# A change to a kernel

A Trainium2 kernel in raw Bass. Each change is traced through the code before it is run; then its result is given, and at the end why.

## The inputs

From the reference program:

~~~python
D_MODEL = 1024
BATCH = 1
SEQ = 512
DEPTH = 2
CONV_CH = D_MODEL // 2
CONV_K = 3
SGU_WIDTH = D_MODEL // 2
SGU_GROUPS = 4
SGU_GROUP_CH = SGU_WIDTH // SGU_GROUPS
CHUNK = 128
ATT_HEADS = 8
HEAD_DIM = 64
ATT_WIDTH = ATT_HEADS * HEAD_DIM
Q_BLOCK = 128
N_BRANCH = 3
D_FF = ((8 * D_MODEL + 3 * 256 - 1) // (3 * 256)) * 256
IN_COLS = 3 * CONV_CH + 2 * SGU_WIDTH + 3 * ATT_WIDTH + N_BRANCH * D_MODEL
EPS = 1e-6
kernel_name = "hybrid_gated_conv_sgu_stickbreaking"
_drawn_inputs = setup_inputs
def setup_inputs(seed: int = 0) -> dict:
    key = jax.random.key(seed)
    ks = jax.random.split(key, 17)
    L, D = DEPTH, D_MODEL
    nrm = lambda k, shape, s: jax.random.normal(k, shape, jnp.float32) * s
    return {
        "x": jax.random.normal(ks[0], (BATCH, SEQ, D), jnp.float32),
        "mix_norm_g": 1.0 + nrm(ks[1], (L, D), 0.02),
        "w_in": nrm(ks[2], (L, D, IN_COLS), D ** -0.5),
        "b_gate": nrm(ks[3], (L, N_BRANCH * D), 0.02),
        "conv_w": nrm(ks[4], (L, CONV_K, CONV_CH), CONV_K ** -0.5),
        "conv_b": nrm(ks[5], (L, CONV_CH), 0.02),
        "sgu_ln_g": 1.0 + nrm(ks[6], (L, SGU_WIDTH), 0.02),
        "sgu_ln_b": nrm(ks[7], (L, SGU_WIDTH), 0.02),
        "sgu_w": nrm(ks[8], (L, SGU_GROUPS, CHUNK, CHUNK), CHUNK ** -0.5),
        "sgu_b": nrm(ks[9], (L, SGU_GROUPS, CHUNK), 0.02),
        "q_norm_g": 1.0 + nrm(ks[10], (L, HEAD_DIM), 0.02),
        "k_norm_g": 1.0 + nrm(ks[11], (L, HEAD_DIM), 0.02),
        "w_branch_out": nrm(ks[12], (L, N_BRANCH, CONV_CH, D), CONV_CH ** -0.5),
        "w_o": nrm(ks[13], (L, D, D), D ** -0.5),
        "ffn_norm_g": 1.0 + nrm(ks[14], (L, D), 0.02),
        "w_gate_up": nrm(ks[15], (L, D, 2 * D_FF), D ** -0.5),
        "w_down": nrm(ks[16], (L, D_FF, D), D_FF ** -0.5),
    }
def setup_inputs(seed=0):
    import zlib
    import numpy as np
    out = dict(_drawn_inputs(seed))
    spreads = {}
    factors = {'b_gate': 7.976,
     'conv_b': 3.722,
     'sgu_ln_g': 8.0,
     'sgu_ln_b': 8.0,
     'sgu_b': 6.004,
     'q_norm_g': 8.0,
     'k_norm_g': 8.0,
     'ffn_norm_g': 2.938}
    for name, (base, spread) in spreads.items():
        noise = np.random.default_rng([zlib.crc32(name.encode()), seed]).standard_normal(out[name].shape)
        drawn = base * np.exp(spread * noise) if base else spread * noise
        out[name] = __import__('jax').numpy.asarray(drawn.astype(out[name].dtype))
    for name, factor in factors.items():
        out[name] = (out[name] * factor).astype(out[name].dtype)
    return out
~~~

## The kernel

This version passes the check below. Parts that the changes do not touch are left out, as marked.

~~~python
from contextlib import ExitStack
import concourse.bass as bass
from concourse import mybir
P = 128
T = 512
NT = T // P
D = 1024
KD = D // P
L = 2
CH = D // 2
KC = CH // P
HD = 64
PAIRS = CH // (2 * HD)
DFF = 2816
KF = DFF // P
PARTS = [(0, 8), (8, 8), (16, 6)]
EPS = 1e-6
MASKED = -1e30
C_B, C_C, C_X, C_U, C_SV, C_Q, C_K, C_V, C_G = [CH * i for i in range(8)] + [8 * CH]
RAW = 4
AHEAD = 3
NB = 4
UP, UA, UM, UO = 10, 8 * 3 + 6, 4 * KD, KD
UF = [2 * n + KD for _, n in PARTS]
B_P, B_A, B_M, B_O = 0, UP, UP + UA, UP + UA + UM
B_F = [B_O + UO, B_O + UO + UF[0], B_O + UO + UF[0] + UF[1]]
UL = B_F[2] + UF[2]
assert UL % RAW == 0
R_GM, R_GF, R_BG, R_CW, R_CB, R_GQ, R_GK, NPAR = 0, 8, 16, 40, 52, 56, 57, 58
Z_BLOCKS = [(0, [0]), (1, [1, 3]), (2, [2])]
Z_AT = {0: 0, 1: 0, 3: 384, 2: 0}
S_AT = {0: 0, 1: 512, 3: 896, 2: 1024}
S_COLS = [(0, 512), (512, 512), (1024, 256)]
M_P, M_PAIR, M_PAIR_LAST = 5, 6, 3
M_LAYER = M_P + (PAIRS - 1) * M_PAIR + M_PAIR_LAST + 1
CHAINS = 2 + 2 * PAIRS
F32 = mybir.dt.float32
F32R = mybir.dt.float32r
ALU = mybir.AluOpType
ACT = mybir.ActivationFunctionType
class Units:
    def __init__(self, quad, off=0):
        self.quad, self.off = quad, off
    def count(self, c, credit=0):
        return self.quad * 4 + (self.off + c + 1 + credit)
    def round(self, c, step=1):
        return self.quad * step + ((self.off + c) // 4 + 1) * step
    def slot(self, c):
        return (self.off + c) % 4
def places(l):
    q = UL // 4
    return {
        "P": Units(l * q),
        "A": lambda j: Units(l * q + (B_A // 4) + j * 2, B_A % 4),
        "M": lambda m: Units(l * q + B_M // 4 + m),
        "O": lambda i: Units(l * q + B_O // 4 + i),
        "GU": lambda p, i: Units(l * q + B_F[p] // 4 + i),
        "WD": lambda p, i: Units(l * q + (B_F[p] + 2 * PARTS[p][1]) // 4 + i),
    }
def build(nc, x, mix_norm_g, w_in, b_gate, conv_w, conv_b, sgu_ln_g, sgu_ln_b, sgu_w, sgu_b,
          q_norm_g, k_norm_g, w_branch_out, w_o, ffn_norm_g, w_gate_up, w_down, out):
    ctx = ExitStack()
    with ctx:
        plan = [(nc.sbuf_base + 31) // 32 * 32]
        def sb(name, shape, dt=F32, at=None):
            size = 4
            for n in shape[1:]:
                size *= n
            if at is None:
                at = plan[0]
                plan[0] += (size + 31) // 32 * 32
            t = nc.alloc_sbuf_tensor_at(name, shape, dt, offset=at)
            offsets[name] = at
            return t
        offsets = {}
        def sem(name):
            return ctx.enter_context(nc.semaphore(name))
# ... lines 78 to 85 left out
        ident_r = sb("ident_r", [P, P], F32R)
        neg_tri = sb("neg_tri", [P, P], F32R)
        neg_ones = sb("neg_ones", [P, P], F32R)
        mask_add = sb("mask_add", [P, P], F32R)
# ... lines 90 to 106 left out
        yc_hi = sb("yc_hi", [P, KC, T], F32R)
        yc_lo = sb("yc_lo", [P, KC, T], F32R)
# ... lines 109 to 120 left out
        QT = sb("QT", [P, T])
        KT = sb("KT", [P, T])
        conv_in = sb("conv_in", [P, 2 + T])
        N0 = sb("N0", [P, T])
        N1 = sb("N1", [P, T])
# ... lines 126 to 128 left out
        q_twice = sb("q_twice", [P, 2, T], F32R)
        k_both = sb("k_both", [P, 2, T], F32R)
        q_lo = sb("q_lo", [P, T], F32R)
        v_hi = sb("v_hi", [P, NT, P], F32R)
        v_lo = sb("v_lo", [P, NT, P], F32R)
        mix_hi = sb("mix_hi", [P, NT, P], F32R)
        mix_lo = sb("mix_lo", [P, NT, P], F32R)
        t_s = sb("t_s", [P, 1280])
        s_hi = sb("s_hi", [P, 1280], F32R)
        s_lo = sb("s_lo", [P, 1280], F32R)
# ... lines 139 to 142 left out
        bank = [ctx.enter_context(nc.psum_tensor(f"bank{i}", [P, T], F32)) for i in range(NB)]
        z = [ctx.enter_context(nc.psum_tensor(f"z{i}", [P, T], F32)) for i in range(3)]
        misc = ctx.enter_context(nc.psum_tensor("misc", [P, T], F32))
# ... lines 146 to 171 left out
        misc_done = sem("misc_done")
        misc_free = sem("misc_free")
# ... lines 174 to 186 left out
        qk_nrm = sem("qk_nrm")
# ... lines 188 to 190 left out
        v_hi_ok = sem("v_hi_ok")
        v_ok = sem("v_ok")
        slab_in = sem("slab_in")
        z_done = sem("z_done")
# ... lines 195 to 199 left out
        a_exp = sem("a_exp")
        a_hi = sem("a_hi")
        a_lo = sem("a_lo")
        yc_hi_ok = sem("yc_hi_ok")
        yc_ok = sem("yc_ok")
        ya_pre = sem("ya_pre")
        ya_hi_ok = sem("ya_hi_ok")
# ... lines 207 to 229 left out
            def cols(w, l, c0, r0=0, kc=KD):
                return w[l].rearrange("(c p) n -> p c n", p=P)[:, r0:r0 + kc, bass.ds(c0, P)]
            def load(at, c, src, kc=KD):
                sp.wait_ge(unit_done, at.count(c))
                sp.dma_start(raw[at.slot(c)][:, 0:kc, :], src).then_inc(raw_full[at.slot(c)], 16)
# ... lines 235 to 263 left out
                def attention_loads(j, last):
                    at = pl["A"](j)
                    order = [C_V + P * j]
                    if not last:
                        order += [C_Q + P * (j + 1), C_K + P * (j + 1)]
                    order += [C_B + P * j, C_C + P * j, C_X + P * j, C_U + P * j, C_G + P * j]
                    for c, c0 in enumerate(order):
                        load(at, c, cols(w_in, l, c0))
# ... lines 272 to 304 left out
            def triangle(t, keep, fill, base, mult, step):
                nc.gpsimd.affine_select(out=t, in_=t, compare_op=keep, fill=fill, base=base,
                                        pattern=[[step, P]], channel_multiplier=mult)
# ... lines 308 to 316 left out
            def square_sum(nth, c):
                pool.wait_ge(x_new, nth + 1)
                dst = sq_sum if c == 0 else sq_one
                nc.gpsimd.tensor_tensor(dst, xT[:, c, :], xT[:, c, :], ALU.mult)
                pool.drain()
                if c:
                    add = nc.gpsimd.tensor_tensor(sq_sum, sq_sum, sq_one, ALU.add)
                    if c == KD - 1:
                        add.then_inc(sq_ok, 1)
                    pool.drain()
            def head_square(nth, src, n_misc=None):
                pool.wait_ge(qk_raw, nth)
                if n_misc is not None:
                    pool.wait_ge(misc_done, n_misc)
                    pool.sem_inc(passed, 1)
                nc.gpsimd.tensor_tensor(S2[:, :], src[:, :], src[:, :], ALU.mult)
                nc.gpsimd.tensor_tensor(sq_hi[:, :], src[:, :], src[:, :], ALU.mult)
                pool.drain()
                nc.gpsimd.tensor_tensor(sq_lo[:, :], S2[:, :], sq_hi[:, :].bitcast(F32), ALU.subtract
                                        ).then_inc(qk_sq, 1)
# ... lines 337 to 358 left out
        def _(pe):
            mm = nc.tensor.matmul
            def unit(at, c, his, los, dsts=None, kc=KD, k0=0, ready=None):
                wh, wl = w_hi[at.slot(c)], w_lo[at.slot(c)]
                dsts = dsts or [bank[at.slot(c)]]
                per = kc // len(dsts)
                def w_hi_passes(k):
                    if ready:
                        pe.wait_ge(ready[0], ready[1] + (k + 1))
                    dst = dsts[k // per]
                    mm(dst[:, :], wh[:, k0 + k, :], his[k], start=(k % per == 0), stop=False)
                    mm(dst[:, :], wh[:, k0 + k, :], los[k], start=False, stop=False)
                def w_lo_pass(k):
                    return mm(dsts[k // per][:, :], wl[:, k0 + k, :], his[k], start=False, stop=(k % per == per - 1))
                pe.wait_ge(bank_free[at.slot(c)], at.round(c))
                pe.wait_ge(hi_done, at.count(c))
                late = 1 if ready else 0
                for k in range(kc - late):
                    w_hi_passes(k)
                pe.wait_ge(lo_done, at.count(c))
                for k in range(kc - late):
                    last = w_lo_pass(k)
                if late:
                    w_hi_passes(kc - 1)
                    last = w_lo_pass(kc - 1)
                last.then_inc(unit_done, 1)
            xh = [xg_hi[:, k, :] for k in range(KD)]
            xl = [xg_lo[:, k, :] for k in range(KD)]
            def turn(dst, src):
                for n in range(4):
                    last = nc.tensor.transpose(dst[:, n * P:(n + 1) * P], src(n), ident[:, :])
                return last
            def four_transposes(n_misc, src, what, value):
                pe.wait_ge(what, value)
                pe.wait_ge(misc_free, n_misc + 1)
                turn(misc, src).then_inc(misc_done, 1)
            def scores(h3, j_pairs, e):
                pe.wait_ge(a_exp, h3 + 3)
                pe.wait_ge(qk_ok, j_pairs * 2 + 2)
                rows = slice(HD * e, HD * e + HD)
                for g, blocks in Z_BLOCKS:
                    for n, i in enumerate(blocks):
                        dst = z[g][:, Z_AT[i]:Z_AT[i] + T - P * i]
                        ks, qs = slice(P * i, P * i + P), slice(P * i, T)
                        mm(dst, k_both[:, e, ks], q_twice[:, e, qs], start=(n == 0), stop=False, skip_group_check=True)
                        mm(dst, k_both[rows, e, ks], q_lo[rows, qs], start=False, stop=False, skip_group_check=True)
                        last = mm(z[g][:, Z_AT[i]:Z_AT[i] + P], ident_r[:, :], mask_add[:, :],
                                  start=False, stop=True, skip_group_check=True)
                    last.then_inc(z_done, 1)
            def cumulate(h3):
                pe.wait_ge(sp_lo, h3 + 3)
                for g, blocks in Z_BLOCKS:
                    for i in blocks:
                        for i2 in range(i, NT):
                            width = T - P * i2
                            at = Z_AT[i] + P * (i2 - i)
                            w = neg_tri if i2 == i else neg_ones
                            for s in (s_hi, s_lo):
                                last = mm(z[g][:, at:at + width], w[:, :], s[:, S_AT[i2]:S_AT[i2] + width],
                                          start=False, stop=(i2 == NT - 1), skip_group_check=True)
                    last.then_inc(cum_done, 1)
            def attend(h3, n_misc, v_count):
                pe.wait_ge(a_lo, h3 + 3)
                pe.wait_ge(v_ok, v_count)
                pe.wait_ge(misc_free, n_misc + 1)
                for i in range(NT):
                    width = T - P * i
                    dst = misc[:, P * i:T]
                    a = slice(S_AT[i], S_AT[i] + width)
                    mm(dst, v_hi[:, i, :], s_hi[:, a], start=(i == 0), stop=False, skip_group_check=True)
                    mm(dst, v_hi[:, i, :], s_lo[:, a], start=False, stop=False, skip_group_check=True)
                    last = mm(dst, v_lo[:, i, :], s_hi[:, a], start=False, stop=(i == NT - 1), skip_group_check=True)
                last.then_inc(misc_done, 1)
            def head_squares(n_misc, nth):
                pe.wait_ge(qk_sq, nth)
                pe.wait_ge(misc_free, n_misc + 1)
                mm(misc[:, :], head_ones[:, :], sq_hi[:, :], start=True, stop=False)
                mm(misc[:, :], head_ones[:, :], sq_lo[:, :], start=False, stop=True).then_inc(misc_done, 1)
            def row_squares(nth):
                pe.wait_ge(sq_ok, nth)
                mm(bank_sq[:, :], neg_ones[:, :].bitcast(F32), sq_sum, start=True, stop=True).then_inc(sq_done, 1)
            def mix(n_misc, j, n_slab):
                pe.wait_ge(slab_in, n_slab)
                pe.wait_ge(misc_free, n_misc + 1)
                for n in range(NT):
                    dst = misc[:, n * P:(n + 1) * P]
                    wh = sw_hi[:, bass.ds(j, 1), :].rearrange("p a t -> p (a t)")
                    wl = sw_lo[:, bass.ds(j, 1), :].rearrange("p a t -> p (a t)")
                    mm(dst, mix_hi[:, n, :], wh, start=True, stop=False)
                    mm(dst, mix_hi[:, n, :], wl, start=False, stop=False)
                    last = mm(dst, mix_lo[:, n, :], wh, start=False, stop=True)
                last.then_inc(misc_done, 1)
# ... lines 451 to 463 left out
            with pe.Fori(0, L) as l:
# ... lines 465 to 490 left out
                def pair(j, last, m0):
                    at = pl["A"](j)
                    h3 = l * 24 + j * 6
                    pairs = l * PAIRS + j
                    scores(h3, pairs, 0)
                    unit(at, 0, xh, xl)
                    unit(at, 1, xh, xl)
                    four_transposes(m0, lambda n: N0[:, n * P:(n + 1) * P], v_raw, pairs + 1)
                    unit(at, 2, xh, xl)
                    cumulate(h3)
                    if last:
                        unit(at, 3, xh, xl)
                        attend(h3, m0 + 1, pairs + 1)
                        scores(h3 + 3, pairs, 1)
                        unit(at, 4, xh, xl)
                        mix(m0 + 2, j, (pairs + 1) * 32)
                        unit(at, 5, xh, xl)
                        return
                    head_squares(m0 + 1, l * 8 + (j * 2 + 3))
                    unit(at, 3, xh, xl)
                    attend(h3, m0 + 2, pairs + 1)
                    scores(h3 + 3, pairs, 1)
                    unit(at, 4, xh, xl)
                    head_squares(m0 + 3, l * 8 + (j * 2 + 4))
                    unit(at, 5, xh, xl)
                    mix(m0 + 4, j, (pairs + 1) * 32)
                    unit(at, 6, xh, xl)
                    cumulate(h3 + 3)
                    unit(at, 7, xh, xl)
                    attend(h3 + 3, m0 + 5, pairs + 1)
                with pe.Fori(0, PAIRS - 1) as j:
                    pair(j, False, m0 + j * M_PAIR)
                m0 = m0 + (PAIRS - 1) * M_PAIR
# ... lines 524 to 530 left out
                def merge(m, first):
# ... lines 532 to 534 left out
                        cumulate(l * 24 + 21)
                    unit(at, 1, xh, xl)
                    if first:
                        attend(l * 24 + 21, m0, (l + 1) * PAIRS)
                        pe.wait_ge(ya_ok, l * KC + KC)
                        pe.wait_ge(yb_ok, l * KC + KC)
                    pe.wait_ge(yb_bank_free, l * KD + m + 1)
                    unit(at, 2, abh, abl, [bank[at.slot(2)], bank_yb])
                    if first:
                        pe.wait_ge(yc_ok, l * 8 + 8)
                    unit(at, 3, ch, cl, kc=KC)
                merge(0, True)
# ... lines 547 to 554 left out
                def gate_up(p, i, first=False):
                    at = pl["GU"](p, i)
                    for c in range(4):
                        unit(at, c, xh, xl, ready=(xg_ok, l * (2 * KD) + KD) if first and c == 0 else None)
                        if first and c == 1:
                            row_squares(l * 2 + 2)
# ... lines 561 to 577 left out
        def _(act):
            af = nc.scalar.activation
            def split_hi(at, c, kc=KD):
                act.wait_ge(raw_full[at.slot(c)], at.round(c, 16))
                af(w_hi[at.slot(c)][:, 0:kc, :], raw[at.slot(c)][:, 0:kc, :], ACT.Copy).then_inc(hi_done, 1)
            def rms_chain(nth, src, count, freed=None):
                act.wait_ge(chain_done, nth + 1)
                op = af(N0[:, :], src[:, :], ACT.Identity, scale=1.0 / count, bias=eps[:, 0:1])
                if freed is not None:
                    op.then_inc(freed, 1)
                act.drain()
                af(N1[:, :], N0[:, :], ACT.Ln)
                act.drain()
                af(N1[:, :], N1[:, :], ACT.Exp, scale=-0.5)
                act.drain()
                af(N2, N1[:, :], ACT.Square).then_inc(chain, 1)
            def xg_round(n_new, c, gain):
                act.wait_ge(x_new, n_new)
                af(xg_hi[:, c, :], xT[:, c, :], ACT.Copy, scale=gain).then_inc(xg_hi_ok, 1)
            def q_round():
                for e in range(2):
                    own = slice(HD * e, HD * e + HD)
                    for rows in (slice(0, HD), slice(HD, P)):
                        last = af(q_twice[rows, e, :], QT[own, :], ACT.Copy)
                last.then_inc(qk_hi, 1)
            def k_round():
                for e in range(2):
                    own = slice(HD * e, HD * e + HD)
                    last = af(k_both[own, e, :], KT[own, :], ACT.Copy)
                last.then_inc(qk_hi, 1)
            def ln_exp_table():
                act.preload_act_table_set("natural_log_exp_and_others")
            def softplus_logs(h3):
                for g, (a, n) in enumerate(S_COLS):
                    act.wait_ge(z_done, h3 + (g + 1))
                    af(t_s[:, a:a + n], z[g][:, 0:n], ACT.Abs)
                act.drain()
                for g, (a, n) in enumerate(S_COLS):
                    af(t_s[:, a:a + n], t_s[:, a:a + n], ACT.Exp, scale=-1.0)
                act.drain()
                for g, (a, n) in enumerate(S_COLS):
                    af(t_s[:, a:a + n], t_s[:, a:a + n], ACT.Ln, bias=1.0).then_inc(z_ln, 1)
            def softplus_hi(h3):
                for g, (a, n) in enumerate(S_COLS):
                    act.wait_ge(sp_ok, h3 + (g + 1))
                    af(s_hi[:, a:a + n], t_s[:, a:a + n], ACT.Copy).then_inc(sp_hi, 1)
            def attention_exp(h3):
                for g, (a, n) in enumerate(S_COLS):
                    act.wait_ge(cum_done, h3 + (g + 1))
                    af(t_s[:, a:a + n], z[g][:, 0:n], ACT.Exp).then_inc(a_exp, 1)
                act.drain()
                for g, (a, n) in enumerate(S_COLS):
                    af(s_hi[:, a:a + n], t_s[:, a:a + n], ACT.Copy).then_inc(a_hi, 1)
            def yc_round(n_misc, j, e):
                rows = slice(HD * e, HD * e + HD)
                act.wait_ge(misc_done, n_misc + 1)
                af(yc_hi[rows, bass.ds(j, 1), :].rearrange("p a t -> p (a t)"), misc[rows, :], ACT.Copy).then_inc(yc_hi_ok, 1)
            def ln_round(l, n):
                act.wait_ge(ln_pre, l * NT + n + 1)
                af(yb_hi[:, :, n * P:(n + 1) * P], (S0, S1)[n % 2][:, :].rearrange("p (g c) -> p g c", g=KC),
                   ACT.Copy).then_inc(ln_hi, 1)
            act.wait_ge(consts, 1)
            start = Units(0)
            act.wait_ge(par_ok, 1)
            for c in range(KD):
                act.wait_ge(x_turned, c + 1)
                af(xg_hi[:, c, :], bank[c % NB][:, :], ACT.Copy, scale=gain0[:, c:c + 1]).then_inc(xg_hi_ok, 1)
                af(xT[:, c, :], bank[c % NB][:, :], ACT.Copy).then_inc(x_new, 1)
                if c == KD - AHEAD:
                    split_hi(start, 0)
            for c in range(1, AHEAD):
                split_hi(start, c)
            with act.Fori(0, L) as l:
# ... lines 651 to 665 left out
                def keep_tokens(c, src):
                    return af(v_tok[:, :, c * P:(c + 1) * P], src[:, :].rearrange("p (n c) -> p n c", n=NT),
                              ACT.Copy)
# ... lines 669 to 684 left out
                af(ln_t[:, :], ln_r[:, :], ACT.Square).then_inc(ln_chain, 1)
                act.wait_ge(misc_done, m0 + 3)
                rms_chain(nchain + 1, misc, HD, misc_free)
                split_hi(at, 9)
                act.wait_ge(qk_nrm, l * 8 + 1)
                q_round()
                act.wait_ge(misc_done, m0 + 4)
                rms_chain(nchain + 2, misc, HD, misc_free)
                ln_round(l, 0)
                split_hi(at, 10)
                act.wait_ge(qk_nrm, l * 8 + 2)
                k_round()
                ln_round(l, 1)
                ln_round(l, 2)
                split_hi(at, 11)
                act.wait_ge(misc_done, m0 + 5)
                af(sw_hi[:, :, :], misc[:, :].rearrange("p (g t) -> p g t", g=KC), ACT.Copy).then_inc(sw_hi_ok, 1)
                ln_round(l, 3)
                split_hi(at, 12)
                m0 = m0 + M_P
                def pair(j, last, m0):
                    at = pl["A"](j)
                    h3 = l * 24 + j * 6
                    pairs = l * PAIRS + j
                    def flat(t):
                        return t[:, bass.ds(j, 1), :].rearrange("p a t -> p (a t)")
                    def mix_slabs():
                        act.wait_ge(ln_ok, l * 4 + 4)
                        act.wait_ge(misc_done, m0 - 1)
                        for dst, src in ((mix_hi, yb_hi), (mix_lo, yb_lo)):
                            act.dma_start(dst[:, :, :].bitcast(F32),
                                          src[:, bass.ds(j, 1), :].rearrange("p a (n c) -> p (a n) c", n=NT).bitcast(F32)
                                          ).then_inc(slab_in, 16)
                    def ya_round():
                        act.wait_ge(ya_pre, pairs + 1)
                        af(flat(ya_hi), S1[:, :], ACT.Copy).then_inc(ya_hi_ok, 1)
                    def gelu_u():
                        act.wait_ge(u_raw, pairs + 1)
                        af(S2[:, :], S2[:, :], ACT.Gelu).then_inc(u_ok, 1)
                    def yb_round():
                        act.wait_ge(yb_pre, pairs + 1)
                        act.sem_inc(passed, 1)
                        af(flat(yb_hi), N0[:, :], ACT.Copy).then_inc(yb_hi_ok, 1)
                    softplus_logs(h3)
                    softplus_hi(h3)
                    split_hi(at, 3)
                    mix_slabs()
                    split_hi(at, 4)
                    act.wait_ge(misc_done, m0 + 1)
                    af(v_hi[:, :, :], misc[:, :].rearrange("p (n c) -> p n c", n=NT), ACT.Copy).then_inc(v_hi_ok, 1)
                    split_hi(at, 5)
                    attention_exp(h3)
                    if last:
                        split_hi(at, 6)
                        yc_round(m0 + 1, j, 0)
                        softplus_logs(h3 + 3)
                        split_hi(at, 7)
                        softplus_hi(h3 + 3)
                        ya_round()
                        split_hi(at, 8)
# ... lines 745 to 748 left out
                    nch = l * CHAINS + (j * 2 + 3)
                    act.wait_ge(misc_done, m0 + 2)
                    rms_chain(nch, misc, HD, misc_free)
                    split_hi(at, 6)
                    yc_round(m0 + 2, j, 0)
                    softplus_logs(h3 + 3)
                    act.wait_ge(qk_nrm, l * 8 + (j * 2 + 3))
                    q_round()
                    split_hi(at, 7)
                    softplus_hi(h3 + 3)
                    act.wait_ge(misc_done, m0 + 4)
                    rms_chain(nch + 1, misc, HD, misc_free)
                    split_hi(at, 8)
                    act.wait_ge(qk_nrm, l * 8 + (j * 2 + 4))
                    k_round()
                    ya_round()
                    split_hi(at, 9)
                    attention_exp(h3 + 3)
                    gelu_u()
                    split_hi(at, 10)
                    yb_round()
                    ln_exp_table()
                    yc_round(m0 + 5, j, 1)
                ln_exp_table()
                with act.Fori(0, PAIRS - 1) as j:
                    pair(j, False, m0 + j * M_PAIR)
# ... lines 775 to 779 left out
                def merge(m, first):
                    at = pl["M"](m)
                    nm = l * KD + m
                    def sigmoid(s, gate, bias):
                        af(s[:, :], gate, ACT.Sigmoid, bias=par[:, bass.ds(m + (R_BG + bias * KD), 1)]).then_inc(g_sig, 1)
                    split_hi(at, 3, KC)
                    if first:
# ... lines 787 to 794 left out
                    act.wait_ge(g_raw, nm * 2 + 2)
                    sigmoid(S2, S2[:, :], 2)
                    if first:
                        yc_round(m0, PAIRS - 1, 1)
                    split_hi(at, 5)
                    split_hi(at, 6)
                    act.wait_ge(merged, nm + 2)
                    af(mid_hi[:, bass.ds(m, 1), :].rearrange("p a t -> p (a t)"), N0[:, :], ACT.Copy).then_inc(mid_hi_ok, 1)
                merge(0, True)
                with act.Fori(1, KD) as m:
                    merge(m, False)
                with act.Fori(0, 2) as i:
                    for c in range(4):
                        split_hi(pl["O"](i), c + 3)
                        xg_round(l * (2 * KD) + (i * 4 + (KD + c + 1)), bass.ds(i * 4 + c, 1),
                                 par[:, bass.ds(i * 4 + (R_GF + c), 1)])
                def gate_up(p, i, first=False):
                    at = pl["GU"](p, i)
                    f0 = PARTS[p][0]
# ... lines 814 to 845 left out
        def _(dve):
            tt, ts, stt = nc.vector.tensor_tensor, nc.vector.tensor_scalar, nc.vector.scalar_tensor_tensor
            copy = nc.vector.tensor_copy
            def split_lo(at, c, kc=KD):
                dve.wait_ge(hi_done, at.count(c))
                r, h, w = raw[at.slot(c)], w_hi[at.slot(c)], w_lo[at.slot(c)]
                tt(w[:, 0:kc, :], r[:, 0:kc, :], h[:, 0:kc, :].bitcast(F32), ALU.subtract).then_inc(lo_done, 1)
            def scaled(at, c, dst):
                dve.wait_ge(unit_done, at.count(c, RAW))
                return tt(dst, bank[at.slot(c)][:, :], rstd[:, :], ALU.mult).then_inc(bank_free[at.slot(c)], 1)
            def newton(nth, dst):
                dve.wait_ge(chain, nth + 1)
                stt(N2, N0[:, :], -0.5, N2, ALU.mult, ALU.mult)
                dve.drain()
                stt(dst, N2, 1.5, N1[:, :], ALU.add, ALU.mult).then_inc(chain_done, 1)
                dve.drain()
            def softplus_sum(h3):
                for g, (a, n) in enumerate(S_COLS):
                    dve.wait_ge(z_ln, h3 + (g + 1))
                    stt(t_s[:, a:a + n], z[g][:, 0:n], 0.0, t_s[:, a:a + n], ALU.max, ALU.add).then_inc(sp_ok, 1)
            def softplus_lo(h3):
                for g, (a, n) in enumerate(S_COLS):
                    dve.wait_ge(sp_hi, h3 + (g + 1))
                    tt(s_lo[:, a:a + n], t_s[:, a:a + n], s_hi[:, a:a + n].bitcast(F32), ALU.subtract).then_inc(sp_lo, 1)
            def attention_lo(h3):
                for g, (a, n) in enumerate(S_COLS):
                    dve.wait_ge(a_hi, h3 + (g + 1))
                    tt(s_lo[:, a:a + n], t_s[:, a:a + n], s_hi[:, a:a + n].bitcast(F32), ALU.subtract).then_inc(a_lo, 1)
            def yc_rest(nth, j, e):
                rows = slice(HD * e, HD * e + HD)
                dve.wait_ge(yc_hi_ok, nth + 1)
                flat = lambda t: t[rows, bass.ds(j, 1), :].rearrange("p a t -> p (a t)")
                tt(flat(yc_lo), misc[rows, :], flat(yc_hi).bitcast(F32), ALU.subtract).then_inc(yc_ok, 1)
                dve.drain()
                dve.sem_inc(misc_free, 1)
            def head_norm(nth_chain, s, gain):
                newton(nth_chain, N1[:, :])
                stt(s[:, :], s[:, :], gain, N1[:, :], ALU.mult, ALU.mult).then_inc(qk_nrm, 1)
            def q_rest(n_qk):
                dve.wait_ge(qk_hi, n_qk)
                for e in range(2):
                    own = slice(HD * e, HD * e + HD)
                    last = tt(q_lo[own, :], QT[own, :], q_twice[own, e, :].bitcast(F32), ALU.subtract)
                last.then_inc(qk_ok, 1)
            def k_rest(n_qk):
                dve.wait_ge(qk_hi, n_qk)
                for e in range(2):
                    own, other = slice(HD * e, HD * e + HD), slice(HD * (1 - e), HD * (1 - e) + HD)
                    last = tt(k_both[other, e, :], KT[own, :], k_both[own, e, :].bitcast(F32), ALU.subtract)
                last.then_inc(qk_ok, 1)
# ... lines 896 to 930 left out
            with dve.Fori(0, L) as l:
# ... lines 932 to 935 left out
                def layer_norm(n):
                    e = (S0, S1)[n % 2]
                    if n >= 2:
                        dve.drain()
                    stt(e[:, :], v_tok[:, n, :], ln_mv[:, n, 0:1], ln_g[:, :], ALU.subtract, ALU.mult)
                    dve.drain()
                    stt(e[:, :], e[:, :], ln_rstd[:, n:n + 1], ln_b[:, :], ALU.mult, ALU.add).then_inc(ln_pre, 1)
                def layer_norm_lo(n):
                    dve.wait_ge(ln_hi, l * 4 + n + 1)
                    tt(yb_lo[:, :, n * P:(n + 1) * P], (S0, S1)[n % 2][:, :].rearrange("p (g c) -> p g c", g=KC),
                       yb_hi[:, :, n * P:(n + 1) * P].bitcast(F32), ALU.subtract).then_inc(ln_ok, 1)
# ... lines 947 to 989 left out
                scaled(at, 7, gates[:, 5, :])
                head_norm(nchain + 2, KT, par[:, R_GK:R_GK + 1])
                layer_norm(1)
                layer_norm_lo(0)
                split_lo(at, 10)
                scaled(at, 8, gates[:, 6, :])
                k_rest(l * 8 + 2)
                layer_norm(2)
                layer_norm_lo(1)
                layer_norm(3)
                split_lo(at, 11)
# ... lines 1001 to 1010 left out
                def pair(j, last, m0):
# ... lines 1012 to 1015 left out
                    def flat(t):
                        return t[:, j1, :].rearrange("p a t -> p (a t)")
                    def tap(k):
                        return par[:, bass.ds(j + (R_CW + 4 * k), 1)]
                    def convolution():
                        dve.drain()
                        tt(conv_in[:, 2:2 + T], S1[:, :], S2[:, :], ALU.mult)
                        dve.drain()
                        ts(S1[:, :], conv_in[:, 2:2 + T], tap(2), par[:, bass.ds(j + R_CB, 1)], ALU.mult, ALU.add)
                        dve.drain()
                        stt(S1[:, :], conv_in[:, 1:1 + T], tap(1), S1[:, :], ALU.mult, ALU.add)
                        dve.drain()
                        stt(S1[:, :], conv_in[:, 0:T], tap(0), S1[:, :], ALU.mult, ALU.add)
                        dve.drain()
                        tt(S1[:, :], S1[:, :], S0[:, :], ALU.mult).then_inc(ya_pre, 1)
                    def ya_rest():
                        dve.wait_ge(ya_hi_ok, pairs + 1)
                        tt(flat(ya_lo), S1[:, :], flat(ya_hi).bitcast(F32), ALU.subtract).then_inc(ya_ok, 1)
                    def yb_rest():
                        dve.wait_ge(yb_hi_ok, pairs + 1)
                        tt(flat(yb_lo), N0[:, :], flat(yb_hi).bitcast(F32), ALU.subtract).then_inc(yb_ok, 1)
                    def v_rest():
                        dve.wait_ge(v_hi_ok, pairs + 1)
                        tt(v_lo[:, :, :], misc[:, :].rearrange("p (n c) -> p n c", n=NT), v_hi[:, :, :].bitcast(F32),
                           ALU.subtract).then_inc(v_ok, 1)
                        dve.drain()
                        dve.sem_inc(misc_free, 1)
                    softplus_sum(h3)
                    softplus_lo(h3)
                    scaled(at, 0, N0[:, :])
                    dve.drain()
                    dve.sem_inc(v_raw, 1)
                    split_lo(at, 3)
                    if last:
                        scaled(at, 1, S0[:, :])
                        split_lo(at, 4)
# ... lines 1052 to 1054 left out
                        attention_lo(h3)
                        scaled(at, 3, S2[:, :])
                        split_lo(at, 6)
                        yc_rest(l * 8 + j * 2, j, 0)
                        softplus_sum(h3 + 3)
                        convolution()
                        softplus_lo(h3 + 3)
                        scaled(at, 4, S2[:, :])
# ... lines 1063 to 1083 left out
                    head_norm(nch, QT, par[:, R_GQ:R_GQ + 1])
                    scaled(at, 3, S0[:, :])
                    split_lo(at, 6)
                    yc_rest(l * 8 + j * 2, j, 0)
                    softplus_sum(h3 + 3)
                    q_rest(l * 8 + (j * 2 + 3))
                    scaled(at, 4, S1[:, :])
                    split_lo(at, 7)
# ... lines 1092 to 1098 left out
                    scaled(at, 6, S2[:, :])
                    dve.drain()
                    dve.sem_inc(u_raw, 1)
                    ya_rest()
                    split_lo(at, 9)
                    attention_lo(h3 + 3)
                    scaled(at, 7, flat(gates))
                    with_u(pairs)
                    split_lo(at, 10)
                    yb_rest()
                    yc_rest(l * 8 + (j * 2 + 1), j, 1)
                def mixed(n_misc, j1):
                    dve.wait_ge(misc_done, n_misc + 1)
                    b = sgu_bias[:, j1, :].broadcast_to([P, NT, P])
                    tt(N0[:, :].rearrange("p (n t) -> p n t", n=NT), misc[:, :].rearrange("p (n t) -> p n t", n=NT),
                       b, ALU.add).then_inc(misc_free, 1)
                def with_u(pairs):
                    dve.drain()
                    dve.wait_ge(u_ok, pairs + 1)
                    tt(N0[:, :], N0[:, :], S2[:, :], ALU.mult).then_inc(yb_pre, 1)
                with dve.Fori(0, PAIRS - 1) as j:
                    pair(j, False, m0 + j * M_PAIR)
# ... lines 1121 to 1123 left out
                def merge(m, first):
# ... lines 1125 to 1135 left out
                    dve.drain()
                    dve.sem_inc(g_raw, 1)
                    if first:
                        yc_rest(l * 8 + 7, PAIRS - 1, 1)
                    else:
                        split_lo(at, 4)
                    dve.wait_ge(g_sig, nm * 3 + 2)
                    dve.wait_ge(unit_done, at.count(2, RAW))
                    tt(N0[:, :], bank[at.slot(2)][:, :], S0[:, :], ALU.mult).then_inc(bank_free[at.slot(2)], 1)
                    tt(N1[:, :], bank_yb[:, :], S1[:, :], ALU.mult).then_inc(yb_bank_free, 1)
                    dve.drain()
                    tt(N0[:, :], N0[:, :], N1[:, :], ALU.add)
# ... lines 1148 to 1150 left out
                    dve.wait_ge(unit_done, at.count(3, RAW))
                    tt(N1[:, :], bank[at.slot(3)][:, :], S2[:, :], ALU.mult).then_inc(bank_free[at.slot(3)], 1)
                    dve.drain()
                    tt(N0[:, :], N0[:, :], N1[:, :], ALU.add).then_inc(merged, 1)
                    dve.wait_ge(mid_hi_ok, l * (KD + KF) + m + 1)
                    tt(mid_lo[:, m1, :].rearrange("p a t -> p (a t)"), N0[:, :],
# ... lines 1157 to 1161 left out
                def renew(at, c, i, prep, gain_row=0, news=0):
                    dve.wait_ge(unit_done, at.count(c, RAW))
                    xc = bass.ds(i * 4 + c, 1)
                    xs = xT[:, xc, :].rearrange("p a t -> p (a t)")
                    tt(xs, xs, bank[at.slot(c)][:, :], ALU.add).then_inc(bank_free[at.slot(c)], 1)
                    if prep:
                        dve.drain()
                        dve.sem_inc(x_new, 1)
                        dve.wait_ge(xg_hi_ok, news + (i * 4 + (c + 1)))
                        stt(xg_lo[:, xc, :].rearrange("p a t -> p (a t)"), xs, par[:, bass.ds(i * 4 + (gain_row + c), 1)],
                            xg_hi[:, xc, :].rearrange("p a t -> p (a t)").bitcast(F32), ALU.mult, ALU.subtract
                            ).then_inc(xg_ok, 1)
# ... lines 1174 to 1217 left out
def kernel(**inputs):
# ... lines 1219 to 1225 left out
    for name in names:
        a = np.ascontiguousarray(inputs[name])
        arrays[f"in_{name}"] = a
        args.append(nc.dram_tensor(f"in_{name}", a.shape, mybir.dt.from_np(a.dtype), kind="ExternalInput").ap())
    out = nc.dram_tensor("out_x", (1, T, D), F32, kind="ExternalOutput").ap()
# ... lines 1231 to 1234 left out
~~~

## The check

Each version is built for the chip and then run in the instruction-level simulator with its race detector on. The run must end, and the outputs must be finite and agree with the reference within bounds. A version can fail by a data race, a semaphore race, a deadlock, NaN or inf, wrong values, a read of memory that it has not written, or a refusal by the build. The simulator fills memory that was never written with NaN and refuses most reads of bytes that still belong to an earlier tile.

## Change 1, to the kernel above

~~~diff
--- before.py
+++ after.py
@@ -129,8 +129,7 @@
         q_twice = sb("q_twice", [P, 2, T], F32R)
         k_both = sb("k_both", [P, 2, T], F32R)
         q_lo = sb("q_lo", [P, T], F32R)
-        v_hi = sb("v_hi", [P, NT, P], F32R)
-        v_lo = sb("v_lo", [P, NT, P], F32R)
+        v_both = sb("v_both", [P, NT * 2, 2, HD], F32R)
         mix_hi = sb("mix_hi", [P, NT, P], F32R)
         mix_lo = sb("mix_lo", [P, NT, P], F32R)
         t_s = sb("t_s", [P, 1280])
@@ -200,6 +199,8 @@
         a_exp = sem("a_exp")
         a_hi = sem("a_hi")
         a_lo = sem("a_lo")
+        yc_half_ok = sem("yc_half_ok")
+        yc_sum = sem("yc_sum")
         yc_hi_ok = sem("yc_hi_ok")
         yc_ok = sem("yc_ok")
         ya_pre = sem("ya_pre")
@@ -402,9 +403,10 @@
                         ks, qs = slice(P * i, P * i + P), slice(P * i, T)
                         mm(dst, k_both[:, e, ks], q_twice[:, e, qs], start=(n == 0), stop=False, skip_group_check=True)
                         mm(dst, k_both[rows, e, ks], q_lo[rows, qs], start=False, stop=False, skip_group_check=True)
-                        last = mm(z[g][:, Z_AT[i]:Z_AT[i] + P], ident_r[:, :], mask_add[:, :],
-                                  start=False, stop=True, skip_group_check=True)
-                    last.then_inc(z_done, 1)
+                    first = [Z_AT[i] // P for i in blocks]
+                    dst = z[g][:, :].rearrange("p (b q) -> p b q", q=P)[:, first[0]::(first[-1] - first[0]) or NT, :]
+                    mm(dst, ident_r[:, :], mask_add[:, :].rearrange("p (a q) -> p a q", a=1).broadcast_to([P, len(first), P]),
+                       start=False, stop=True, skip_group_check=True).then_inc(z_done, 1)
             def cumulate(h3):
                 pe.wait_ge(sp_lo, h3 + 3)
                 for g, blocks in Z_BLOCKS:
@@ -417,7 +419,7 @@
                                 last = mm(z[g][:, at:at + width], w[:, :], s[:, S_AT[i2]:S_AT[i2] + width],
                                           start=False, stop=(i2 == NT - 1), skip_group_check=True)
                     last.then_inc(cum_done, 1)
-            def attend(h3, n_misc, v_count):
+            def attend(h3, n_misc, v_count, e):
                 pe.wait_ge(a_lo, h3 + 3)
                 pe.wait_ge(v_ok, v_count)
                 pe.wait_ge(misc_free, n_misc + 1)
@@ -425,9 +427,10 @@
                     width = T - P * i
                     dst = misc[:, P * i:T]
                     a = slice(S_AT[i], S_AT[i] + width)
-                    mm(dst, v_hi[:, i, :], s_hi[:, a], start=(i == 0), stop=False, skip_group_check=True)
-                    mm(dst, v_hi[:, i, :], s_lo[:, a], start=False, stop=False, skip_group_check=True)
-                    last = mm(dst, v_lo[:, i, :], s_hi[:, a], start=False, stop=(i == NT - 1), skip_group_check=True)
+                    mm(dst, v_both[:, 2 * i + e, :, :].rearrange("p a d -> p (a d)"), s_hi[:, a],
+                       start=(i == 0), stop=(i == NT - 1), skip_group_check=True)
+                    last = mm(misc[0:HD, P * i:T], v_both[:, 2 * i + e, 0, :], s_lo[:, a],
+                              start=False, stop=(i == NT - 1), skip_group_check=True)
                 last.then_inc(misc_done, 1)
             def head_squares(n_misc, nth):
                 pe.wait_ge(qk_sq, nth)
@@ -500,7 +503,7 @@
                     cumulate(h3)
                     if last:
                         unit(at, 3, xh, xl)
-                        attend(h3, m0 + 1, pairs + 1)
+                        attend(h3, m0 + 1, pairs + 1, 0)
                         scores(h3 + 3, pairs, 1)
                         unit(at, 4, xh, xl)
                         mix(m0 + 2, j, (pairs + 1) * 32)
@@ -508,7 +511,7 @@
                         return
                     head_squares(m0 + 1, l * 8 + (j * 2 + 3))
                     unit(at, 3, xh, xl)
-                    attend(h3, m0 + 2, pairs + 1)
+                    attend(h3, m0 + 2, pairs + 1, 0)
                     scores(h3 + 3, pairs, 1)
                     unit(at, 4, xh, xl)
                     head_squares(m0 + 3, l * 8 + (j * 2 + 4))
@@ -517,7 +520,7 @@
                     unit(at, 6, xh, xl)
                     cumulate(h3 + 3)
                     unit(at, 7, xh, xl)
-                    attend(h3 + 3, m0 + 5, pairs + 1)
+                    attend(h3 + 3, m0 + 5, pairs + 1, 1)
                 with pe.Fori(0, PAIRS - 1) as j:
                     pair(j, False, m0 + j * M_PAIR)
                 m0 = m0 + (PAIRS - 1) * M_PAIR
@@ -535,7 +538,7 @@
                         cumulate(l * 24 + 21)
                     unit(at, 1, xh, xl)
                     if first:
-                        attend(l * 24 + 21, m0, (l + 1) * PAIRS)
+                        attend(l * 24 + 21, m0, (l + 1) * PAIRS, 1)
                         pe.wait_ge(ya_ok, l * KC + KC)
                         pe.wait_ge(yb_ok, l * KC + KC)
                     pe.wait_ge(yb_bank_free, l * KD + m + 1)
@@ -628,14 +631,18 @@
                 act.drain()
                 for g, (a, n) in enumerate(S_COLS):
                     af(s_hi[:, a:a + n], t_s[:, a:a + n], ACT.Copy).then_inc(a_hi, 1)
-            def yc_round(n_misc, j, e):
+            def yc_half(n_misc):
+                act.wait_ge(misc_done, n_misc + 1)
+                af(N1[0:HD, :], misc[HD:P, :], ACT.Copy).then_inc(yc_half_ok, 1)
+            def yc_round(nth, j, e):
                 rows = slice(HD * e, HD * e + HD)
-                act.wait_ge(misc_done, n_misc + 1)
-                af(yc_hi[rows, bass.ds(j, 1), :].rearrange("p a t -> p (a t)"), misc[rows, :], ACT.Copy).then_inc(yc_hi_ok, 1)
+                act.wait_ge(yc_sum, nth + 1)
+                af(yc_hi[rows, bass.ds(j, 1), :].rearrange("p a t -> p (a t)"), N1[rows, :], ACT.Copy).then_inc(yc_hi_ok, 1)
             def ln_round(l, n):
                 act.wait_ge(ln_pre, l * NT + n + 1)
                 af(yb_hi[:, :, n * P:(n + 1) * P], (S0, S1)[n % 2][:, :].rearrange("p (g c) -> p g c", g=KC),
                    ACT.Copy).then_inc(ln_hi, 1)
+            ln_exp_table()
             act.wait_ge(consts, 1)
             start = Units(0)
             act.wait_ge(par_ok, 1)
@@ -691,9 +698,9 @@
                 act.wait_ge(misc_done, m0 + 4)
                 rms_chain(nchain + 2, misc, HD, misc_free)
                 ln_round(l, 0)
-                split_hi(at, 10)
                 act.wait_ge(qk_nrm, l * 8 + 2)
                 k_round()
+                split_hi(at, 10)
                 ln_round(l, 1)
                 ln_round(l, 2)
                 split_hi(at, 11)
@@ -731,13 +738,14 @@
                     mix_slabs()
                     split_hi(at, 4)
                     act.wait_ge(misc_done, m0 + 1)
-                    af(v_hi[:, :, :], misc[:, :].rearrange("p (n c) -> p n c", n=NT), ACT.Copy).then_inc(v_hi_ok, 1)
+                    af(v_both[:, :, 0, :], misc[:, :].rearrange("p (n c) -> p n c", c=HD), ACT.Copy).then_inc(v_hi_ok, 1)
                     split_hi(at, 5)
                     attention_exp(h3)
                     if last:
                         split_hi(at, 6)
-                        yc_round(m0 + 1, j, 0)
+                        yc_half(m0 + 1)
                         softplus_logs(h3 + 3)
+                        yc_round(l * 8 + j * 2, j, 0)
                         split_hi(at, 7)
                         softplus_hi(h3 + 3)
                         ya_round()
@@ -750,25 +758,28 @@
                     act.wait_ge(misc_done, m0 + 2)
                     rms_chain(nch, misc, HD, misc_free)
                     split_hi(at, 6)
-                    yc_round(m0 + 2, j, 0)
+                    act.wait_ge(qk_nrm, l * 8 + (j * 2 + 3))
+                    yc_half(m0 + 2)
                     softplus_logs(h3 + 3)
-                    act.wait_ge(qk_nrm, l * 8 + (j * 2 + 3))
+                    yc_round(l * 8 + j * 2, j, 0)
                     q_round()
                     split_hi(at, 7)
                     softplus_hi(h3 + 3)
                     act.wait_ge(misc_done, m0 + 4)
+                    act.wait_ge(yc_ok, l * 8 + (j * 2 + 1))
                     rms_chain(nch + 1, misc, HD, misc_free)
                     split_hi(at, 8)
                     act.wait_ge(qk_nrm, l * 8 + (j * 2 + 4))
                     k_round()
-                    ya_round()
                     split_hi(at, 9)
                     attention_exp(h3 + 3)
+                    ya_round()
                     gelu_u()
                     split_hi(at, 10)
                     yb_round()
                     ln_exp_table()
-                    yc_round(m0 + 5, j, 1)
+                    yc_half(m0 + 5)
+                    yc_round(l * 8 + (j * 2 + 1), j, 1)
                 ln_exp_table()
                 with act.Fori(0, PAIRS - 1) as j:
                     pair(j, False, m0 + j * M_PAIR)
@@ -795,7 +806,8 @@
                     act.wait_ge(g_raw, nm * 2 + 2)
                     sigmoid(S2, S2[:, :], 2)
                     if first:
-                        yc_round(m0, PAIRS - 1, 1)
+                        yc_half(m0)
+                        yc_round(l * 8 + 7, PAIRS - 1, 1)
                     split_hi(at, 5)
                     split_hi(at, 6)
                     act.wait_ge(merged, nm + 2)
@@ -871,13 +883,16 @@
                 for g, (a, n) in enumerate(S_COLS):
                     dve.wait_ge(a_hi, h3 + (g + 1))
                     tt(s_lo[:, a:a + n], t_s[:, a:a + n], s_hi[:, a:a + n].bitcast(F32), ALU.subtract).then_inc(a_lo, 1)
+            def yc_add(nth, e):
+                dve.wait_ge(yc_half_ok, nth + 1)
+                tt(N1[HD * e:HD * e + HD, :], N1[0:HD, :], misc[0:HD, :], ALU.add).then_inc(yc_sum, 1)
+                dve.drain()
+                dve.sem_inc(misc_free, 1)
             def yc_rest(nth, j, e):
                 rows = slice(HD * e, HD * e + HD)
                 dve.wait_ge(yc_hi_ok, nth + 1)
                 flat = lambda t: t[rows, bass.ds(j, 1), :].rearrange("p a t -> p (a t)")
-                tt(flat(yc_lo), misc[rows, :], flat(yc_hi).bitcast(F32), ALU.subtract).then_inc(yc_ok, 1)
-                dve.drain()
-                dve.sem_inc(misc_free, 1)
+                tt(flat(yc_lo), N1[rows, :], flat(yc_hi).bitcast(F32), ALU.subtract).then_inc(yc_ok, 1)
             def head_norm(nth_chain, s, gain):
                 newton(nth_chain, N1[:, :])
                 stt(s[:, :], s[:, :], gain, N1[:, :], ALU.mult, ALU.mult).then_inc(qk_nrm, 1)
@@ -990,11 +1005,11 @@
                 scaled(at, 7, gates[:, 5, :])
                 head_norm(nchain + 2, KT, par[:, R_GK:R_GK + 1])
                 layer_norm(1)
+                k_rest(l * 8 + 2)
                 layer_norm_lo(0)
                 split_lo(at, 10)
+                layer_norm(2)
                 scaled(at, 8, gates[:, 6, :])
-                k_rest(l * 8 + 2)
-                layer_norm(2)
                 layer_norm_lo(1)
                 layer_norm(3)
                 split_lo(at, 11)
@@ -1036,15 +1051,15 @@
                         tt(flat(yb_lo), N0[:, :], flat(yb_hi).bitcast(F32), ALU.subtract).then_inc(yb_ok, 1)
                     def v_rest():
                         dve.wait_ge(v_hi_ok, pairs + 1)
-                        tt(v_lo[:, :, :], misc[:, :].rearrange("p (n c) -> p n c", n=NT), v_hi[:, :, :].bitcast(F32),
+                        tt(v_both[:, :, 1, :], misc[:, :].rearrange("p (n c) -> p n c", c=HD), v_both[:, :, 0, :].bitcast(F32),
                            ALU.subtract).then_inc(v_ok, 1)
                         dve.drain()
                         dve.sem_inc(misc_free, 1)
-                    softplus_sum(h3)
-                    softplus_lo(h3)
                     scaled(at, 0, N0[:, :])
                     dve.drain()
                     dve.sem_inc(v_raw, 1)
+                    softplus_sum(h3)
+                    softplus_lo(h3)
                     split_lo(at, 3)
                     if last:
                         scaled(at, 1, S0[:, :])
@@ -1055,8 +1070,9 @@
                         attention_lo(h3)
                         scaled(at, 3, S2[:, :])
                         split_lo(at, 6)
+                        yc_add(l * 8 + j * 2, 0)
+                        softplus_sum(h3 + 3)
                         yc_rest(l * 8 + j * 2, j, 0)
-                        softplus_sum(h3 + 3)
                         convolution()
                         softplus_lo(h3 + 3)
                         scaled(at, 4, S2[:, :])
@@ -1084,8 +1100,9 @@
                     head_norm(nch, QT, par[:, R_GQ:R_GQ + 1])
                     scaled(at, 3, S0[:, :])
                     split_lo(at, 6)
+                    yc_add(l * 8 + j * 2, 0)
+                    softplus_sum(h3 + 3)
                     yc_rest(l * 8 + j * 2, j, 0)
-                    softplus_sum(h3 + 3)
                     q_rest(l * 8 + (j * 2 + 3))
                     scaled(at, 4, S1[:, :])
                     split_lo(at, 7)
@@ -1099,13 +1116,14 @@
                     scaled(at, 6, S2[:, :])
                     dve.drain()
                     dve.sem_inc(u_raw, 1)
-                    ya_rest()
                     split_lo(at, 9)
                     attention_lo(h3 + 3)
+                    ya_rest()
                     scaled(at, 7, flat(gates))
                     with_u(pairs)
                     split_lo(at, 10)
                     yb_rest()
+                    yc_add(l * 8 + (j * 2 + 1), 1)
                     yc_rest(l * 8 + (j * 2 + 1), j, 1)
                 def mixed(n_misc, j1):
                     dve.wait_ge(misc_done, n_misc + 1)
@@ -1136,7 +1154,9 @@
                     dve.drain()
                     dve.sem_inc(g_raw, 1)
                     if first:
+                        yc_add(l * 8 + 7, 1)
                         yc_rest(l * 8 + 7, PAIRS - 1, 1)
+                        dve.drain()
                     else:
                         split_lo(at, 4)
                     dve.wait_ge(g_sig, nm * 3 + 2)
~~~

### Trace

1. The diff, in order.
 - `v_hi`, `v_lo` become `v_both` [P, 8, 2, 64].
 - New semaphores `yc_half_ok` and `yc_sum`.
 - `scores`: one mask matmul per z bank.
 - `attend`: a packed hi/lo stationary plus a 64-column matmul into `misc[0:64]`; callers pass e.
 - ACT: `yc_half` writes `N1[0:64]`; `yc_round` reads N1; one early table preload.
 - ACT layer start: `split_hi(at, 10)` goes after `k_round`.
 - ACT `pair`: v copy into `v_both`, `yc_half`/`yc_round` pairs, a moved `qk_nrm` wait, a new `yc_ok` wait, `ya_round` later.
 - ACT `merge`: `yc_half` before `yc_round`.
 - DVE: `yc_add` takes over `misc_free`; `yc_rest` reads N1; `k_rest`, `layer_norm(2)`, `scaled(at, 0, N0)` and `ya_rest` move; a drain in `merge`.

2. `v_both`. Old size is 2·4·128·4 = 4096 bytes per partition; new is 8·2·64·4 = 4096. No growth. `misc` viewed with c=64 gives n = 2·i+e, since column 128·i+64·e+d is token block i, head half e. ACT writes index 0 for all n, DVE writes index 1, and `v_ok` follows both before `attend`. Could the next pair overwrite it while PE still reads? The copy waits for `misc_done` of transposes that PE issues after the previous `attend`; the Trainium skill's tensor engine page states that matmuls complete in program order. Safe.

3. `scores` mask. For [0], `first`=[0], step 0 or 4, so `0::4` selects block 0. For [1,3], `first`=[0,3], step 3, so `0::3` of four selects 0 and 3, columns 0:128 and 384:512, exactly Z_AT 0 and 384. For [2], block 0. The mask repeats 1, 2, 1 times, N is at most 256, and destination and moving shapes agree. Does the delayed mask meet clear bits? Block 1 starts the bank and writes 0:384; block 3 writes 384:512 without start and sets those bits; the mask then adds to both. `z_done` still rises once per bank, on its last matmul: three per head, as `h3 + (g + 1)` expects.

4. `attend`. At i=0 the 128-column stationary, hi in 0..63 and lo in 64..127, starts all 512 columns. The second matmul adds hi·s_lo to partitions 0..63, where bits are set. At i=3, columns 384:512 follow the same way. The sum of the halves is hi·s_hi + hi·s_lo + lo·s_hi, the old three terms. Does stop=True ahead of the last matmul end anything? The Trainium skill's PSUM page says `last_mm` behaves as 0x0, and `skip_group_check=True` is passed. The increment is on the final matmul.

5. Operand legality of the new vector work. `af(N1[0:HD, :], misc[HD:P, :]` shifts 64 to 0 on quadrant starts. `yc_add` takes one SBUF and one PSUM input, both starting at partition 0, so the one-PSUM-input limit holds. For e=0 it is in place; for e=1 it writes 64..127 and reads 0..63, disjoint.

6. Bank `misc` handoff. DVE reads only after `yc_half_ok`, hence after ACT's read. `dve.drain()` then precedes `misc_free` +1, one per head as formerly. `yc_round` and `yc_rest` no longer read `misc`, so PE may refill it.

7. Counts. For j=0 the indices are l·8 and l·8+1; for j=2, l·8+4 and +5; for j=3, l·8+6 and, in `merge`, l·8+7. `yc_half_ok`, `yc_sum`, `yc_hi_ok` and `yc_ok` each rise once per head, eight per layer, so every nth+1 agrees. Each new semaphore has one incrementing engine.

8. N1 as shared scratch, head 0, j<3. Does `yc_half` overwrite N1 while `head_norm` reads it? ACT now waits for `qk_nrm` first, whose increment is on the `stt` reading N1. Does the second `rms_chain` overwrite what `yc_rest` reads? `act.wait_ge(yc_ok, l * 8 + (j * 2 + 1))` is the count after head 0 of pair j. Ordered.

9. N1, head 1. Before `yc_half(m0 + 5)`, ACT has waited for the second `qk_nrm`, so that normalisation is complete. Afterwards `yc_rest` reads N1 on DVE. ACT next writes it in the following pair, after `softplus_hi` waited for `sp_ok`; on DVE, `softplus_sum` now follows `scaled(at, 0, N0)` and a drain, which follow `yc_rest`. The same chain covers the last pair's `yc_half`. In `merge`, `yc_half` follows `g_raw`, raised after a DVE drain behind the earlier `yc_rest`. DVE's later write `tt(N1[:, :], bank_yb...` follows `yc_rest` and the new drain, and ACT's read is complete through `yc_hi_ok`. RAW on DVE from `yc_add` to `yc_rest` has the drain and the ACT round trip.

10. Possible cycle around head 0. ACT: `yc_half`, `softplus_logs`, `yc_round`. DVE: `yc_add`, `softplus_sum`, `yc_rest`. `yc_add` needs only the first; logs need `z_done` from `scores(h3 + 3)`, issued directly after `attend`; `softplus_sum` needs the logs; `yc_round` needs `yc_add`; `yc_rest` needs `yc_round`. No cycle. The last pair matches.

11. Moved `scaled(at, 0, N0)`. Unit 0 follows `scores` on PE and its split was made ahead, so no softplus result is needed. N0's former readers: `yb_rest` precedes on DVE with the drain in `yc_add` between, and ACT's read ended before `yb_hi_ok`. For j=0 the chain on N0 ended through `chain`. `v_raw` still follows a drain.

12. Moved `ya_round`/`ya_rest`. ACT reaches it after `attention_exp(h3 + 3)`, needing `cumulate` behind unit 6; DVE reaches `ya_rest` after `attention_lo`. Then `gelu_u` meets `with_u`. S1 is not rewritten in the printed lines before `ya_rest`. Lines 1092 to 1098 are left out and unchanged.

13. Layer start. ACT: `ln_round` 0, `k_round`, split 10, `ln_round` 1, 2. DVE: `layer_norm(1)`, `k_rest`, lo 0, `split_lo` 10, `layer_norm(2)`, `scaled` 8, lo 1. `k_rest` needs `k_round`, which needs `ln_pre` 1 and `qk_nrm` 2, both earlier on DVE. S0 is rewritten only after lo 0 has waited for `ln_hi`, with a drain first. Load 10 needs unit 6, so no cycle with `scaled` 8.

14. Preload: the act table loads before any activation, while later loads remain in place; Copy and scale do not depend on the set. Nothing written is affected.

15. Weighing. No step found a failure. The riskiest access is the reuse of N1 between `yc_rest` and the second `rms_chain`, closed by the new `yc_ok` wait; next is the strided mask destination, whose indices work out. Left-out parts of `pair` and `merge` could hold another N1 user. The forecast is that the version passes.

Verdict before the run: it passes the check (chance of passing: 85 in 100).

### Result

The version passed the check.

## Why change 1 passed

A near version failed with a data race:

~~~text
RaceCondition: Single-core race (core 0)
WRITE(N1_104) without proper synchronization with prior op READ(N1_104) which is DVE instruction #99, but this WRITE is only synchronized with DVE instructions through #96.
Prior Instruction I-5208 : DVE TensorScalarPtr out=[dt.float32@QT_100_set:[[512, 128], [1, 512]]] in=[dt.float32@QT_100_set:[[512, 128], [1, 512]], dt.float32@par_75_set+56:[[64, 128], [1, 1]], dt.float32@N1_104_set:[[512, 128], [1, 512]]] op0=AluOpType.mult reverse0=False op1=AluOpType.mult reverse1=False apply_transpose=False is_tensor_scalar_addr=False is_scalar_tensor_tensor=True is_tensor_tensor_scan=False negate_second_output=False  update:S[qk_nrm]++1
[cut]
~~~

From that version to this one:

~~~diff
--- before.py
+++ after.py
@@ -759,8 +759,8 @@
                     rms_chain(nch, misc, HD, misc_free)
                     split_hi(at, 6)
+                    act.wait_ge(qk_nrm, l * 8 + (j * 2 + 3))
                     yc_half(m0 + 2)
                     softplus_logs(h3 + 3)
                     yc_round(l * 8 + j * 2, j, 0)
-                    act.wait_ge(qk_nrm, l * 8 + (j * 2 + 3))
                     q_round()
                     split_hi(at, 7)
~~~

The place that the near version broke is N1, already scratch for `rms_chain` and `newton`, which the change also uses for the halves of yc. In the non-last pair, `head_norm(nch, QT, ...)` on DVE ends with an `stt` that reads `N1[:, :]` and raises `qk_nrm`. On ACT, `yc_half(m0 + 2)` now writes `N1[0:HD, :]`. Before the change ACT wrote `yc_hi` and, in `softplus_logs`, `t_s` there but not N1, so the `qk_nrm` wait could stand later, in front of `q_round()`.

The passing version places `act.wait_ge(qk_nrm, l * 8 + (j * 2 + 3))` ahead of `yc_half`, so the write follows the read. The near version had the same wait after `yc_round`. Its message fits: the prior op is the DVE TensorScalarPtr on QT that reads N1 and carries `update:S[qk_nrm]++1`, and the N1 write was synchronized with DVE only through #96, not #99. The message is cut before the writing instruction; of the ACT lines that the wait moved over, only `yc_half(m0 + 2)` writes N1.

The deciding rule is from the message and the code: a write on one engine needs a wait that covers another engine's earlier read of the same bytes. The later reuse, by the second `rms_chain`, is held by `act.wait_ge(yc_ok, l * 8 + (j * 2 + 1))`.

The trace in hindsight. The forecast was right. Step 8 decided it: it asks whether `yc_half` overwrites N1 while `head_norm` reads it, and closes with the moved `qk_nrm` wait, the exact line that the near version had elsewhere. The counts recompute: 4096 bytes for both V layouts, `first` of [0], [0,3] and [0], three `z_done` per head, eight `yc_sum` per layer. Steps 12 and 15 rest partly on left-out lines of `pair` and `merge`; the pass settles for the checker that no unseen access to N1 or S1 races. The strided mask destination and the repeated mask operand are likewise accepted by build and simulator; no run on the chip is shown.

To carry over. When a change makes a buffer that another engine reads into scratch for a new write, check that a wait that covers that read stands before the new write, not merely before the old consumer.
